# A change to a kernel

A Trainium2 kernel in raw Bass. Each change is traced through the code before it is run; then its result is given, and at the end why.

## The inputs

From the reference program:

~~~python
D_MODEL = 1024
BATCH = 1
SEQ = 256
DEPTH = 2
DEC_BATCH = 1
DEC_SEQ = 32
PAST_LEN = 512
CHUNK = 64
PLE_DIM = 256
MLA_HEADS = 8
NOPE_DIM = 64
ROPE_DIM = 32
V_DIM = 64
Q_LORA = 384
KV_LORA = 256
ROPE_THETA = 10000.0
Q_BLOCK = 128
ATTN_SCALE = (NOPE_DIM + ROPE_DIM) ** -0.5
HG_HEADS = 4
HG_DK = 128
HG_DV = 128
HG_FDIM = HG_HEADS * HG_DK
HG_IDIM = HG_HEADS * HG_DV
HG_BLOCK = 16
N_GROUPS = 4
EXPERTS_PER_GROUP = 8
N_EXPERTS = N_GROUPS * EXPERTS_PER_GROUP
TOP_K = 2
D_EXPERT = 512
MOE_BLOCK = 128
DN_ALPHA = (2 * DEPTH) ** 0.25
DN_BETA = (8 * DEPTH) ** -0.25
EPS = 1e-6
SPLITS = (Q_LORA, KV_LORA, ROPE_DIM, HG_FDIM, HG_FDIM, HG_IDIM, HG_IDIM, D_MODEL, D_MODEL)
D_IN = Q_LORA + KV_LORA + ROPE_DIM + 2 * HG_FDIM + 2 * HG_IDIM + 2 * D_MODEL
kernel_name = 'hybrid_mla_hgrn2_hmoe_stream_step'
~~~

The reference program's inputs, by name, type and shape:

~~~text
x_prompt: float32 [1, 256, 1024]
x_sample: float32 [1, 32, 1024]
p_prompt: float32 [2, 1, 256, 256]
p_sample: float32 [2, 1, 32, 256]
cache_ckv: float32 [2, 1, 512, 256]
cache_krope: float32 [2, 1, 512, 32]
state_hgrn: float32 [2, 1, 4, 128, 128]
ln0_g: float32 [1024]
ln0_b: float32 [1024]
w_in: float32 [2, 1024, 4768]
q_norm: float32 [2, 384]
w_uq: float32 [2, 384, 768]
kv_norm: float32 [2, 256]
w_uk: float32 [2, 256, 8, 64]
w_uv: float32 [2, 256, 8, 64]
hg_lb: float32 [2, 512]
hg_norm: float32 [2, 512]
w_br_a: float32 [2, 512, 1024]
w_br_b: float32 [2, 512, 1024]
w_out: float32 [2, 1024, 1024]
ln1_g: float32 [2, 1024]
ln1_b: float32 [2, 1024]
w_router_group: float32 [2, 1024, 4]
w_router_expert: float32 [2, 1024, 32]
w_e_gate: float32 [2, 32, 1024, 512]
w_e_up: float32 [2, 32, 1024, 512]
w_e_down: float32 [2, 32, 512, 1024]
w_ple: float32 [2, 256, 1024]
w_ple_gate: float32 [2, 1024, 1024]
ln2_g: float32 [2, 1024]
ln2_b: float32 [2, 1024]
~~~

## The kernel

This version passes the check below. Parts that the changes do not touch are left out, as marked.

~~~python
import numpy as np
import concourse.bass as bass
from concourse import mybir
from contextlib import ExitStack
F32 = mybir.dt.float32
I32 = mybir.dt.int32
U32 = mybir.dt.uint32
ALU = mybir.AluOpType
ACT = mybir.ActivationFunctionType
AX = mybir.AxisListType
D = 1024
SEQ, DEC, PAST = 256, 32, 512
DEPTH = 2
CHUNK = 64
HEADS, NOPE, ROPE, VDIM = 8, 64, 32, 64
QK = NOPE + ROPE
QL, KVL = 384, 256
# ... lines 18 to 21 left out
ALPHA = (2 * DEPTH) ** 0.25
# ... lines 23 to 25 left out
P = 128
NT = [128, 128, 32]
T0 = [0, 128, 256]
T = 288
# ... lines 30 to 35 stand in the diff
C_END = C_ROPE + 3 * 64
def constants():
# ... lines 38 to 56 left out
    for i in range(3):
        pos = (np.arange(P) + (T0[i] if i < 2 else PAST)).astype(np.float32)
# ... lines 59 to 62 left out
def mask_rows():
    r = np.zeros((2, 2, SEQ), np.float32)
    for i in range(2):
        r[0, i, 2 * i * CHUNK:(2 * i + 1) * CHUNK] = 1.0
# ... lines 67 to 78 stand in the diff
    out += [("pl",)]
    out += [("pg", j, h) for j in range(2) for h in range(2)]
    return out
PIECES = weight_pieces()
MOE_PIECES = [(w, h, e) for w in ("eg", "eu", "ed") for h in range(2) for e in range(QUAD)]
LAYER_PIECES = len(PIECES) + QUADS * len(MOE_PIECES)
OFF = dict(cq=(0, 384), kv=(384, 672), f=(672, 1184), q=(1184, 1696), i=(1696, 2208), g=(2208, 2720),
# ... lines 86 to 105 stand in the diff
        for h in range(HH):
            if h < HH - 1:
                j += [("E", t, h + 1, b) for b in range(SUM_BANKS[t])]
            j += [("A", t, h, b) for b in range(SUM_BANKS[t])]
# ... lines 110 to 120 stand in the diff
    j += [("pT", t) for t in range(3)]
# ... lines 122 to 140 left out
        for layer in range(DEPTH):
# ... lines 142 to 153 left out
    def number(self, key, g=0):
        return self.at[key][0] + 1 + (g * len(MOE_JOBS) if key[1] == "moe" else 0)
    def bank(self, key):
        return self.at[key][1]
    def uses(self, key, g=0):
        return self.at[key][2] + (g * self.moe_uses[self.at[key][1]] if key[1] == "moe" else 0)
class Steps:
    def __init__(self, eng, sem):
        self.eng, self.sem, self.n, self.per, self.g = eng, sem, 0, 0, None
    def step(self, ins):
        self.n += 1
        ins.then_inc(self.sem, 1)
        self.eng.wait_ge(self.sem, self.n if self.g is None else self.n + self.g * self.per)
    def enter(self, per):
        self.per, self.first = per, self.n
    def leave(self, turns):
        assert self.n - self.first == self.per, (self.n - self.first, self.per)
        self.n, self.g = self.first + turns * self.per, None
def last_use(key):
    name = key[0]
    if name in ("cq", "kv", "f", "q", "i", "g"):
# ... lines 175 to 177 left out
    if name in ("uk", "uv"):
# ... lines 179 to 185 stand in the diff
          ln0_g, ln0_b, w_in, q_norm, w_uq, kv_norm, w_uk, w_uv, hg_lb, hg_norm,
# ... lines 187 to 191 left out
    with ctx:
        def sb(name, cols, dt=F32):
            return ctx.enter_context(nc.sbuf_tensor(name, [P, cols], dt))
        def sem(name):
            return ctx.enter_context(nc.semaphore(name))
        ring = sb("ring", RING * SLOT)
        cst = sb("cst", C_END)
        x = sb("x_sb", 3 * D)[:, :].rearrange("p (t d) -> p t d", t=3)
        xT = sb("xT", 8 * T)[:, :].rearrange("p (c t) -> p c t", c=8)
        lnw = sb("lnw", 2 * D)[:, :].rearrange("p (k d) -> p k d", k=2)
# ... lines 202 to 208 left out
        def carve(start, *shape):
            n = int(np.prod(shape))
            assert start + n <= 22112
            a = arena[:, start:start + n]
            if len(shape) == 2:
                return a.rearrange("p (a b) -> p a b", a=shape[0])
            if len(shape) == 3:
                return a.rearrange("p (a b c) -> p a b c", a=shape[0], b=shape[1])
            return a
        cq = carve(0, 3, QL)
# ... lines 219 to 224 left out
        Y = 4320
# ... lines 226 to 228 left out
        ckvT = carve(Y + 3072, 2, T)
# ... lines 230 to 236 left out
        cT = carve(Y, 2, KEYS)
# ... lines 238 to 241 left out
        AT = Z + 1952
        aT = carve(AT, 4, T)
        H = AT + 1152
        lf = carve(H, 3, 512)
        hk = carve(H + 1536, 3, 512)
        hq = carve(H + 3072, 3, 512)
        hv = carve(H + 4608, 3, 512)
        hg = carve(H + 6144, 3, 512)
# ... lines 250 to 257 left out
        oT = carve(10240, 4, T)
# ... lines 259 to 266 stand in the diff
        pT = carve(3840, 2, T)
# ... lines 268 to 283 left out
        extra_w = [carve(13312 + i * SLOT, SLOT) for i in range(QUAD)]
        cst_c = cst[:, :]
# ... lines 286 to 291 stand in the diff
        suf = cst[:, C_SUF:C_SUF + P]
# ... lines 293 to 306 left out
        oss = sm[:, 96:108]
# ... lines 308 to 314 stand in the diff
        consts_in = sem("consts_in")
# ... lines 316 to 318 left out
        lnw_in = sem("lnw_in")
# ... lines 320 to 345 left out
        att_out = sem("att_out")
# ... lines 347 to 353 stand in the diff
        route_v = sem("route_v")
# ... lines 355 to 370 left out
        def job_done(eng, key, g=0):
            eng.wait_ge(matmuls_done, book.number(key, g))
        def job_read(eng, key, g=0):
            eng.wait_ge(bank_emptied[book.bank(key)], book.uses(key, g) + 1)
# ... lines 375 to 377 left out
        def emptied(ins, key):
            return ins.then_inc(bank_emptied[book.bank(key)], 1)
        def bank(key):
            return banks[book.bank(key)]
        def further_passes(eng, layer, turn, body, each_pass=None):
            eng.wait_ge(counts_out, layer + 1)
            fullest = eng.value_load(counts[0:1, 0:1], min_val=0, max_val=T)
            with eng.If(fullest > CAP):
                with eng.Fori(1, MAX_PASS) as k:
                    if each_pass:
                        each_pass()
                    with eng.Fori(0, QUADS) as g:
                        tokens = eng.value_load(counts[0:1, bass.ds(g + 1, 1)], min_val=0, max_val=T)
                        with eng.If(tokens > k * CAP):
                            body(g, eng.snap(turn))
                            eng.reg_add(turn, turn, 1)
# ... lines 394 to 399 left out
            return b[:, 0:4 * step].rearrange("p (c t) -> p c t", c=4)[:, :, 0:NT[t]]
# ... lines 401 to 407 stand in the diff
            shape[axis] = n
            return a.broadcast_to(shape)
        @block.sync
        def _(sp):
            def wait_used(n, g=0):
                layer, k = divmod(n, LAYER_PIECES)
                if k < len(PIECES):
                    job_done(sp, (layer,) + last_use(PIECES[k]))
                    return
                quad, i = divmod(k - len(PIECES), len(MOE_PIECES))
                w, h, _ = MOE_PIECES[i]
                if h == 0:
                    order = ("eg", "eu", "ed").index(w) + 1
                    sp.wait_ge(halves_used, 3 * (QUADS * layer + quad) + order + g * 3)
# ... lines 422 to 431 stand in the diff
            sp.dma_start(lnw[:, 0, :], ln0_g.partition_broadcast(P)).then_inc(ln0_in, 16)
            sp.dma_start(lnw[:, 1, :], ln0_b.partition_broadcast(P)).then_inc(ln0_in, 16)
            sp.dma_start(ident, consts[:, C_ID:C_ID + P]).then_inc(ident_in, 16)
            for layer in range(DEPTH):
                win = w_in[layer].rearrange("(p c) n -> p c n", c=8)
                for key in PIECES:
                    n = piece_number(layer, key)
                    name = key[0]
                    if n == RING // 2:
                        sp.dma_start(cst_c[:, C_ID + P:C_END], consts[:, C_ID + P:C_END]).then_inc(consts_in, 16)
                    if name in ("cq", "kv", "f", "q", "i", "g"):
                        a, b = OFF[name]
                        load(n, 4, b - a, win[:, 4 * key[1]:4 * key[1] + 4, a:b])
                    elif name in ("ga", "gb"):
# ... lines 446 to 467 left out
                with sp.Fori(0, QUADS - 1) as g:
                    for i, (w, h, e) in enumerate(MOE_PIECES):
                        src = experts[w][bass.ds(g * QUAD + (QUAD + e), 1), :, h, :].rearrange("e p n -> p e n")
                        load(first + len(MOE_PIECES) + i, 1, SLOT, src, g)
        @block.gpsimd
        def _(pool):
# ... lines 474 to 476 left out
            def load_ln(k, g_row, b_row):
                pool.wait_ge(ln_out, 3 * k)
                pool.dma_start(lnw[:, 0, :], g_row.partition_broadcast(P)).then_inc(lnw_in, 16)
                pool.dma_start(lnw[:, 1, :], b_row.partition_broadcast(P)).then_inc(lnw_in, 16)
            for layer in range(DEPTH):
# ... lines 482 to 495 left out
                for t in range(3):
                    job_read(pool, (layer, "kv", t))
                    dst = ckv_p[layer, 0, T0[t]:T0[t] + P, :] if t < 2 else ckv_s[layer, 0]
                    pool.dma_start(dst, ckv[0:NT[t], t, :]).then_inc(stored, 16)
                    pool.wait_ge(kr_out, 3 * layer + t + 1)
                    dst = krope_p[layer, 0, T0[t]:T0[t] + P, :] if t < 2 else krope_s[layer, 0]
                    pool.dma_start(dst, krp[0:NT[t], t, NOPE:QK]).then_inc(stored, 16)
# ... lines 503 to 506 left out
                job_read(pool, (layer, "aTs"))
                pool.memset(state[0][:, :, :], 0.0).then_inc(zeroed, 1)
                pool.dma_start(state[1][:, :, :], state_hgrn[layer, 0].rearrange("h k v -> k h v")).then_inc(state_in, 16)
                for i in range(2):
                    job_read(pool, (layer, "Sn", 1 + i))
                    dst = (state_p if i == 0 else state_s)[layer, 0].rearrange("h k v -> k h v")
                    pool.dma_start(dst, state[i][:, :, :]).then_inc(stored, 16)
                job_read(pool, (layer, "oT", 2))
# ... lines 515 to 521 stand in the diff
            pool.wait_ge(ln_out, 3 * (1 + 2 * DEPTH))
            for t in range(3):
                dst = y_prompt[0, T0[t]:T0[t] + P, :] if t < 2 else y_sample[0]
                pool.dma_start(dst, x[0:NT[t], t, :]).then_inc(stored, 16)
            pool.wait_ge(stored, 16 * (8 * DEPTH + 3))
        @block.tensor
        def _(pe):
            def open_bank(key, g=0):
                if book.at[key][2]:
# ... lines 531 to 538 stand in the diff
                return pe.matmul(out, lhsT, rhs, start=first, stop=last, skip_group_check=True)
            def project(layer, key, tiles, lhs, width, names, blocks=4):
                ns = [piece_number(layer, nm) for nm in names]
                for n in ns:
                    arrived(n)
                for t in tiles:
                    b = open_bank((layer,) + key + (t,))
                    k = 0
                    for n in ns:
                        w = slot(n)[:, 0:blocks * width].rearrange("p (c n) -> p c n", c=blocks)
                        for c in range(blocks):
                            first, last = k == 0, k == blocks * len(ns) - 1
                            tokens = lhs[:, k, T0[t]:T0[t] + NT[t]]
                            if t == 2 and width == 512:
                                for cols, out in cuts(b, t):
                                    ins = mm(out, tokens, w[:, c, cols], first, last)
                            else:
                                ins = mm(b[0:NT[t], 0:width], tokens, w[:, c, :], first, last)
                            k += 1
                    done(ins)
            def transposes(layer, key, parts, wait=None):
                b = open_bank((layer,) + key)
                for a, m, src in parts:
                    ins = pe.transpose(b[0:m, a:a + src.shape[0]], src, ident[0:src.shape[0], 0:src.shape[0]])
                done(ins)
            turn = pe.alloc_register("pe_turn")
            pe.reg_mov(turn, 0)
# ... lines 566 to 568 left out
            for layer in range(DEPTH):
# ... lines 570 to 573 left out
                for t in range(3):
                    for h in range(2):
# ... lines 576 to 582 stand in the diff
                    job_read(pe, (layer, "cq", t))
                    pe.wait_ge(kr_out, 3 * layer + t + 1)
                    n = NT[t]
                    transposes(layer, ("cT", t), [(c * P, P, cq[0:n, t, c:QL:3]) for c in range(3)]
                               + [(3 * P, QK, krp[0:n, t, :])])
# ... lines 588 to 594 stand in the diff
                    n = piece_number(layer, ("uq", h))
                    arrived(n)
                    w = slot(n)[:, 0:1152].rearrange("p (c n) -> p c n", c=3)
                    for t in range(3):
                        b = open_bank((layer, "uq", t, h))
                        for c in range(3):
                            ins = mm(b[0:NT[t], 0:384], cqT[:, c, T0[t]:T0[t] + NT[t]], w[:, c, :], c == 0, c == 2)
# ... lines 602 to 630 left out
                for i in range(2):
                    nkeys = P * (i + 1)
                    per = 512 // nkeys
                    for h in range(2):
                        job_read(pe, (layer, "qT", i, h))
                    for n in range(HEADS // per):
                        b = open_bank((layer, "S", i, n))
                        for k in range(per):
                            h = n * per + k
# ... lines 640 to 646 stand in the diff
                            transposes(layer, ("PT", i, kt, h),
# ... lines 648 to 662 left out
                for k in range(4):
                    transposes(layer, ("cc", k), [(c * P, P, cache[:, k, c:KVL:2]) for c in range(2)] + [(256, QK, krc[:, k, :])])
                combined("i", (2,))
# ... lines 666 to 671 stand in the diff
                b = open_bank((layer, "ql"))
# ... lines 673 to 676 left out
                for k in range(4):
                    job_read(pe, (layer, "cc", k))
                job_read(pe, (layer, "ql"))
                qs = qTs[0:QK, :, :].rearrange("p h q -> p (h q)")
                for r in range(2):
                    b = open_bank((layer, "ss", r))
                    for c in range(2):
                        mm(b[:, 0:PAST], qlatT[:, c, r * P:(r + 1) * P], cT[:, c, 0:PAST], c == 0, False)
                    done(mm(b[:, 0:PAST], qs[:, r * P:(r + 1) * P], kcT[0:QK, 0:PAST], False, True))
                b = open_bank((layer, "ss", 2))
                for r in range(2):
                    for c in range(2):
# ... lines 689 to 695 stand in the diff
                    parts = []
                    for kt in tiles:
# ... lines 698 to 704 stand in the diff
                for c in range(2):
# ... lines 706 to 709 left out
                combined("g", (2,))
                job_read(pe, (layer, "lat"))
                b = open_bank((layer, "aTs"))
# ... lines 713 to 728 left out
                def begin_tile(t):
# ... lines 730 to 732 left out
                    pe.wait_ge(lf_out, 3 * layer + t + 1)
# ... lines 734 to 741 stand in the diff
                    lo = FIRST_LEVEL[t]
# ... lines 743 to 771 left out
                    for h in range(HH):
                        c = slice(h * DK, (h + 1) * DK)
                        mm(b[0:n, c], att[0:n, h, 0:n], hv[0:n, t, c], True, False)
# ... lines 775 to 778 left out
                    for h in range(HH):
                        c = slice(h * DK, (h + 1) * DK)
                        ins = mm(b[:, c], hk[0:n, t, c], hv[0:n, t, c], True, True)
# ... lines 782 to 790 stand in the diff
                    job_read(pe, (layer, "oT", t))
# ... lines 792 to 798 stand in the diff
                    pe.wait_ge(mg_out, 6 * layer + 4 + t)
                    for h in range(2):
                        if t < 2:
                            parts = [((c % 4) * P, P, mg[:, t, c * P:(c + 1) * P]) for c in range(4 * h, 4 * h + 4)]
                        else:
                            parts = [(0, P, mg[:, t, h * P:(h + 1) * P])]
                        transposes(layer, ("mT", t, h), parts)
# ... lines 806 to 808 left out
                for t in range(3):
                    for h in range(2):
                        job_read(pe, (layer, "mT", t, h))
# ... lines 812 to 869 left out
                pe.wait_ge(sel_out, (QUADS + 1) * layer + 1)
# ... lines 871 to 875 left out
                with pe.Fori(0, QUADS) as g:
# ... lines 877 to 892 left out
                    pe.wait_ge(sel_out, (QUADS + 1) * layer + 2 + g)
# ... lines 894 to 965 left out
        def _(act):
# ... lines 967 to 976 left out
            def read_x(key_name, layer, dst):
                for t in range(3):
# ... lines 979 to 981 left out
                    src = transposed(bank(key), t, key_name == "mT")
                    emptied(act.copy(dst[:, 0:4, T0[t]:T0[t] + n], src), key)
            turn = act.alloc_register("act_turn")
# ... lines 985 to 987 left out
            for layer in range(DEPTH):
# ... lines 989 to 1008 left out
                if layer == 1:
                    act.wait_ge(lb_v, 1)
                    step(act.activation(one_mlb, ln_lb, ACT.Sigmoid, scale=-1.0))
# ... lines 1012 to 1014 left out
                    for t in range(3):
                        act.wait_ge(f_gap, t + 1)
                        w = fw[0:NT[t], t, :]
# ... lines 1018 to 1036 stand in the diff
                        job_done(act, key)
                        emptied(act.copy(q[0:NT[t], t, 384 * h:384 * h + 384], bank(key)[0:NT[t], 0:384]), key)
                for t in range(2):
                    key = (layer, "V", t)
                    job_done(act, key)
                    emptied(act.copy(val[:, t, :], bank(key)[:, :]), key)
                for t in range(2):
                    key = (layer, "qT", t, 0)
                    job_done(act, key)
                    src = bank(key)[0:QK, :].rearrange("p (h t) -> p h t", h=4)
                    emptied(act.copy(qT[0:QK, 0:4, T0[t]:T0[t] + P], src), key)
                key = (layer, "qTs")
                job_done(act, key)
                emptied(act.copy(qTs[0:QK, :, :], bank(key)[0:QK, 0:256].rearrange("p (h t) -> p h t", h=HEADS)), key)
                for i in range(2):
                    nkeys = P * (i + 1)
                    per = 512 // nkeys
                    for n in range(HEADS // per):
                        key = (layer, "S", i, n)
                        act.wait_ge(nmax, 8 * layer + 2 * i + n + 1)
                        for k in range(per):
                            h = n * per + k
# ... lines 1059 to 1065 stand in the diff
                        emptied(act.copy(probT[:, kt, 0:4, :], bank(key)[:, :].rearrange("p (h t) -> p h t", h=4)), key)
                    key = (layer, "aT", i)
                    job_done(act, key)
                    emptied(act.copy(aT[:, :, T0[i]:T0[i] + P], bank(key)[:, :].rearrange("p (c t) -> p c t", c=4)), key)
                for k in range(4):
                    key = (layer, "cc", k)
                    job_done(act, key)
                    b = bank(key)
# ... lines 1074 to 1079 stand in the diff
                new = bank((layer, "ss", 2))
                for r in range(2):
                    key = (layer, "ss", r)
# ... lines 1083 to 1086 left out
                                         bias=nb[:, r:r + 1], scale=SCALE, accum_out=psum_[:, 2 * r + 1:2 * r + 2])
                    if r == 0:
# ... lines 1089 to 1095 stand in the diff
                    if i == 0:
                        ins = act.copy(probT_s[:, 0:2, :], bank(key)[:, :].rearrange("p (k t) -> p k t", k=2))
# ... lines 1098 to 1108 stand in the diff
                def decays(t, h):
# ... lines 1110 to 1118 left out
                def begin_tile(t):
# ... lines 1120 to 1122 left out
                    emptied(act.copy(hqT[:, :, 0:n], bank(key)[:, :].rearrange("p (h t) -> p h t", h=HH)[:, :, 0:n]), key)
                    decays(t, 0)
                begin_tile(0)
                for t in range(3):
                    n = NT[t]
                    key = (layer, "suf", t)
                    job_done(act, key)
# ... lines 1130 to 1135 stand in the diff
                        c = slice(h * DK, (h + 1) * DK)
# ... lines 1137 to 1139 left out
                    o4 = oss[0:n, 4 * t:4 * t + 4]
# ... lines 1141 to 1164 stand in the diff
                    job_done(act, key)
                    src = bank(key)[:, 0:256].rearrange("p (c t) -> p c t", c=2)[:, :, 0:NT[t]]
                    emptied(act.copy(pT[:, :, T0[t]:T0[t] + NT[t]], src), key)
                layer_norm(1 + 2 * layer, (0, 1))
                for j in range(2):
                    for t in range(3):
                        w = held(t)
                        key = (layer, "pl", j, t)
                        job_done(act, key)
                        emptied(act.copy(pgate[:, t, w * j:w * j + w], bank(key)[:, 0:w]), key)
                    if j == 0:
                        layer_norm(1 + 2 * layer, (2,))
                read_x("t1", layer, xT)
# ... lines 1178 to 1210 left out
                def more(g, n):
                    for r in range(6):
                        act.wait_ge(more_matmuls, n * 9 + 1 + (0, 2, 3, 4, 5, 7)[r])
                        for e in range(QUAD):
                            src = experts[r // 2][bass.ds(g * QUAD + e, 1), :, r % 2, :].rearrange("e p n -> p (e n)")
                            act.dma_start(extra_w[e], src).then_inc(more_weights, 16)
                        if r == 2:
                            act.activation(eh[:, :], banks[3][:, :], ACT.Silu).then_inc(more_gated, 1)
# ... lines 1219 to 1227 left out
        def _(dve):
            steps = Steps(dve, vec_step)
            step = steps.step
            def layer_norm(k, t, src):
# ... lines 1232 to 1241 left out
                dve.tensor_tensor(xt, xt, lnw[0:n, 1, :], ALU.add).then_inc(ln_out, 1)
            def read_x(key_name, layer, dst):
                for t in range(3):
# ... lines 1245 to 1247 left out
                    src = transposed(bank(key), t, key_name == "mT")
# ... lines 1249 to 1257 left out
            turn = dve.alloc_register("dve_turn")
# ... lines 1259 to 1264 left out
            for layer in range(DEPTH):
# ... lines 1266 to 1290 left out
                for t in range(3):
# ... lines 1292 to 1302 left out
                    else:
                        dve.tensor_tensor(kt, kt, one_mlb[0:n, :], ALU.mult).then_inc(hk_out, 1)
# ... lines 1305 to 1340 left out
                for i in range(2):
                    nkeys = P * (i + 1)
                    per = 512 // nkeys
                    for n in range(HEADS // per):
# ... lines 1345 to 1348 left out
                        dve.tensor_scalar(nb[:, hs], mx[:, hs], -SCALE, None, ALU.mult).then_inc(nmax, 1)
                    for n in range(HEADS // per):
# ... lines 1351 to 1354 left out
                        dve.tensor_tensor(pr, pr, bcast(prec[:, hs], 2, nkeys), ALU.mult).then_inc(prob_out, 1)
# ... lines 1356 to 1365 left out
                for r in range(2):
# ... lines 1367 to 1370 left out
                    dve.tensor_scalar(nb[:, r:r + 1], mx[:, 2 * r:2 * r + 1], -SCALE, None, ALU.mult).then_inc(nmax, 1)
                for r in range(2):
# ... lines 1373 to 1380 left out
                    dve.tensor_scalar(pr, pr, prec[:, r:r + 1], None, ALU.mult).then_inc(prob_s_out, 1)
# ... lines 1382 to 1384 left out
                def products(t, h):
# ... lines 1386 to 1395 left out
                    dve.tensor_tensor(qo, d[:, 0:nl, :], bcast(hqT[:, h, 0:n], 1, nl), ALU.mult).then_inc(qh_out, 1)
                    dve.tensor_tensor(ko, d[:, 0:nl, :], bcast(hkT[:, h, 0:n], 1, nl), ALU.mult).then_inc(kh_out, 1)
# ... lines 1398 to 1406 left out
                for t in range(3):
# ... lines 1408 to 1412 left out
                    dve.tensor_tensor(hk[0:n, t, :], hk[0:n, t, :], osb[0:n, :], ALU.mult).then_inc(ksuf_out, 1)
                    for h in range(HH):
# ... lines 1415 to 1418 left out
                        for k in range(nbk):
# ... lines 1420 to 1424 left out
                            src = bank(key)[0:n, 0:nn * n].rearrange("p (l t) -> p l t", l=nn)
                            emptied(dve.tensor_tensor(a[0:n, ls, :], src, m, ALU.mult), key)
# ... lines 1427 to 1433 left out
                    for h in range(HH):
                        c = slice(h * DK, (h + 1) * DK)
                        ins = dve.scalar_tensor_tensor(osb[0:n, c], bank(key)[0:n, c], oss[0:n, 4 * t + h:4 * t + h + 1],
# ... lines 1437 to 1443 stand in the diff
                    if t == 0:
# ... lines 1445 to 1448 left out
                    for h in range(HH):
                        c = slice(h * DK, (h + 1) * DK)
                        ins = dve.scalar_tensor_tensor(st[:, h, :], st[:, h, :], bend[:, 4 * t + h:4 * t + h + 1],
                                                       bank(key)[:, c], ALU.mult, ALU.add)
                    emptied(ins, key)
                    job_read(dve, key)
# ... lines 1455 to 1476 stand in the diff
                        dve.tensor_tensor(part, part, other, ALU.add).then_inc(mg_out, 1)
                read_x("mT", layer, mT)
                for j in range(2):
                    for t in range(3):
                        key = (layer, "wo", j, t)
                        job_done(dve, key)
                        for cols, src in cuts(bank(key), t):
                            xt = x[0:NT[t], t, 512 * j + cols.start:512 * j + cols.stop]
                            ins = dve.scalar_tensor_tensor(xt, xt, ALPHA, src, ALU.mult, ALU.add)
# ... lines 1486 to 1490 left out
                for t in range(3):
# ... lines 1492 to 1513 left out
                    dve.tensor_scalar(r[:, 42:43], r[:, 24:25], -1.0, None, ALU.mult).then_inc(route_e, 1)
# ... lines 1515 to 1596 left out
                def more(g, n):
# ... lines 1598 to 1605 left out
                    dve.tensor_tensor(hid[:, :], eh[:, :], banks[4][:, :], ALU.mult).then_inc(more_read, 1)
# ... lines 1607 to 1645 left out
~~~

## The check

Each version is built for the chip and then run in the instruction-level simulator with its race detector on. The run must end, and the outputs must be finite and agree with the reference within bounds. A version can fail by a data race, a semaphore race, a deadlock, NaN or inf, wrong values, a read of memory that it has not written, or a refusal by the build. The simulator fills memory that was never written with NaN and refuses most reads of bytes that still belong to an earlier tile.

## Change 1, to the kernel above

~~~diff
--- before.py
+++ after.py
@@ -30,6 +30,7 @@
 KEYS = PAST + DEC
 LEVELS = 7
 RING, SLOT = 8, 2048
+EXTRA = 4
 QUAD, QUADS, CAP = 4, EXPERTS // 4, 32
 MAX_PASS = -(-T // CAP)
 C_ID, C_LEV, C_SUF, C_MASK, C_TRI, C_ONE, C_IOTA, C_ROPE = np.cumsum([0, 128, 1024, 128, 1024, 128, 128, 32]).tolist()
@@ -67,12 +68,13 @@
         r[1, i, (2 * i + 1) * CHUNK:(2 * i + 2) * CHUNK] = -BIG
     return r
 SUM_BANKS = [2, 2, 1]
+EARLY_GATES = [[("ga", 0, 1)], [("gb", 0, 0)], [("gb", 0, 2), ("gb", 0, 1)]]
 FIRST_LEVEL = [0, 0, 2]
 def weight_pieces():
     out = []
-    out += [(name, h) for name in ("cq", "kv", "f", "q") for h in range(2)]
+    out += [(name, h) for name in ("cq", "kv", "f", "q", "i") for h in range(2)]
     out += [("uq", 0), ("uq", 1), ("uk", 0), ("uv", 0)]
-    out += [(name, h) for name in ("i", "g") for h in range(2)]
+    out += [("g", 0), ("g", 1)]
     for j in range(2):
         out += [("ga", j, 0), ("ga", j, 1), ("gb", j, 0), ("gb", j, 1), ("bra", j), ("brb", j)]
     out += [("wo", j, h) for j in range(2) for h in range(2)]
@@ -86,20 +88,19 @@
            ga=(2720, 3744), gb=(3744, 4768))
 def tensor_jobs():
     j = [("tx", t, h) for t in range(3) for h in range(2)]
-    for name in ("cq", "kv", "f"):
+    for name in ("cq", "kv", "f", "q"):
         j += [(name, t) for t in range(3)]
-    j += [("cT", t) for t in range(3)] + [("kvT", t) for t in range(3)]
-    j += [("q", t) for t in range(3)]
+    j += [("cT", t) for t in range(3)] + [("kvT", t) for t in range(3)] + [("i", 0)]
     j += [("uq", t, h) for h in range(2) for t in range(3)]
     j += [("kT", i) for i in range(4)] + [("V", t) for t in range(2)]
     j += [("qT", t, h) for t in range(2) for h in range(2)] + [("qTs",)]
     for i in range(2):
-        j += [("S", i, n) for n in range(2 + 2 * i)] + [("i", i)]
+        j += [("S", i, n) for n in range(2 + 2 * i)] + [("i", 1) if i == 0 else ("g", 0)]
         j += [("PT", i, kt, h) for kt in range(i + 1) for h in range(2)]
         j += [("aT", i)]
-    j += [("cc", k) for k in range(4)] + [("i", 2)] + [("wuT", i) for i in range(4)] + [("ql",)]
-    j += [("ss", 0), ("ss", 1), ("ss", 2), ("g", 0)] + [("PTs", i) for i in range(3)]
-    j += [("g", 1), ("lat",), ("g", 2), ("aTs",)]
+    j += [("cc", k) for k in range(4)] + [("i", 2)] + [("wuT", i) for i in range(4)] + [("g", 1), ("ql",)]
+    j += [("ss", 0), ("ss", 1), ("ss", 2), ("ga", 0, 0)] + [("PTs", i) for i in range(3)]
+    j += [("ga", 0, 2), ("lat",), ("g", 2), ("aTs",)]
     j += [("hq", 0), ("hk", 0), ("E", 0, 0, 0), ("E", 0, 0, 1)]
     for t in range(3):
         j += [("suf", t)]
@@ -110,11 +111,7 @@
         j += [("o", t), ("Sn", t)]
         if t < 2:
             j += [("hq", t + 1), ("hk", t + 1)] + [("E", t + 1, 0, b) for b in range(SUM_BANKS[t + 1])]
-        j += [("ga", 0, t)]
-        if t == 2:
-            j += [("gb", 0, 0)]
-        j += [("oT", t)]
-    j += [("gb", 0, 1), ("gb", 0, 2)]
+        j += EARLY_GATES[t] + [("oT", t)]
     j += [(w, 0, t) for w in ("bra", "brb") for t in range(3)]
     j += [(w, 1, t) for w in ("ga", "gb", "bra", "brb") for t in range(3)]
     j += [("mT", t, h) for t in range(3) for h in range(2)]
@@ -179,7 +176,25 @@
         return ("aTs",)
     if name == "pl":
         return ("pl", 1, 2)
+    if name in ("ga", "gb") and key[1] == 0:
+        return (name, 0, 1)
     return (name, key[1], 2)
+def place_pieces():
+    slots, fills, before = [], [], []
+    count, last = [0] * (RING + EXTRA), [None] * (RING + EXTRA)
+    for layer in range(DEPTH):
+        start = len(PIECES) * layer
+        order = [(start + k) % RING for k in range(len(PIECES))]
+        turn = list(range(RING, RING + EXTRA)) + [(start + len(PIECES) + k) % RING for k in range(RING)]
+        order += turn * (QUADS * len(MOE_PIECES) // len(turn))
+        for i in order:
+            slots.append(i)
+            fills.append(count[i])
+            before.append(last[i])
+            count[i] += 1
+            last[i] = len(slots) - 1
+    return slots, fills, before
+SLOT_OF, FILLS, BEFORE = place_pieces()
 def piece_number(layer, key):
     return layer * LAYER_PIECES + PIECES.index(key)
 def build(nc, x_prompt, x_sample, p_prompt, p_sample, cache_ckv, cache_krope, state_hgrn,
@@ -259,8 +274,11 @@
         state = [carve(11392, HH, DK), carve(11904, HH, DK)]
         att = carve(12416, HH, 128)
         mg = carve(H, 3, D)
-        gate_a = [lnw.rearrange("p k d -> p (k d)")[:, 0:1536].rearrange("p (t n) -> p t n", t=3), carve(H + 3072, 3, 512)]
-        gate_b = carve(H + 4608, 3, 512)
+        early = lnw.rearrange("p k d -> p (k d)")
+        gate_a = [[early[:, 0:512], early[:, 512:1024], early[:, 1024:1536]]]
+        gate_a += [[carve(H + 3072 + 512 * t, 512) for t in range(3)]]
+        gate_b = [[early[:, 1536:2048], None, early[:, 1536 - P:1536]]]
+        gate_b += [[carve(H + 4608 + 512 * t, 512) for t in range(3)]]
         mT = xT
         acc = carve(0, 3, D)
         pin = carve(3072, 3, PLE)
@@ -286,6 +304,7 @@
         counts = sb("counts", 16, I32)
         rtmp = sb('rtmp', HEADS * 64)[:, :].rearrange('p (h c) -> p h c', h=HEADS)
         lbtmp = rtmp[:, :, :].rearrange('p h c -> p (h c)')
+        gate_b[0][1] = lbtmp
         ident = cst[:, C_ID:C_ID + P]
         levs = cst[:, C_LEV:C_LEV + 1024].rearrange("p (l t) -> p l t", l=8)
         maskc = cst[:, C_MASK:C_MASK + 1024].rearrange("p (l t) -> p l t", l=8)
@@ -308,7 +327,7 @@
         mvs = sm[:, 108:114]
         bend = sm[:, 116:128]
         banks = [ctx.enter_context(nc.psum_tensor(f"bank{b}", [P, 512], F32)) for b in range(BANKS)]
-        ring_full = [sem(f"ring_full{i}") for i in range(RING)]
+        ring_full = [sem(f"ring_full{i}") for i in range(RING + EXTRA)]
         halves_used = sem("halves_used")
         matmuls_done = sem("matmuls_done")
         bank_emptied = [sem(f"bank_emptied{b}") for b in range(BANKS)]
@@ -347,7 +366,8 @@
         ksuf_out = sem("ksuf_out")
         o_sq = sem("o_sq")
         o_out = sem("o_out")
-        first_gate = sem("first_gate")
+        early_gates = sem("early_gates")
+        out_gates = sem("out_gates")
         mg_out = sem("mg_out")
         x_mix = sem("x_mix")
         route_e = sem("route_e")
@@ -401,7 +421,8 @@
         def held(t):
             return 512 if t < 2 else P
         def slot(n):
-            return ring[:, (n % RING) * SLOT:(n % RING + 1) * SLOT]
+            i = SLOT_OF[n]
+            return ring[:, i * SLOT:(i + 1) * SLOT] if i < RING else extra_w[i - RING]
         def bcast(ap, axis, n):
             a = ap.unsqueeze(axis)
             shape = list(a.shape)
@@ -422,10 +443,12 @@
                 else:
                     job_done(sp, (layer, "moe") + dict(eg=("G",), eu=("U",), ed=("Y", 1))[w], g + quad)
             def load(n, c, cols, src, g=0):
-                if n >= RING:
-                    wait_used(n - RING, g)
+                if SLOT_OF[n] >= RING and n % LAYER_PIECES < len(PIECES) + EXTRA:
+                    job_done(sp, (n // LAYER_PIECES, "mT", 2, 1))
+                elif BEFORE[n] is not None:
+                    wait_used(BEFORE[n], g)
                 dst = slot(n)[:, 0:c * cols].rearrange("p (c n) -> p c n", c=c)
-                sp.dma_start(dst, src).then_inc(ring_full[n % RING], 16)
+                sp.dma_start(dst, src).then_inc(ring_full[SLOT_OF[n]], 16)
             for t in range(3):
                 src = x_prompt[0, T0[t]:T0[t] + P, :] if t < 2 else x_sample[0]
                 sp.dma_start(x[0:NT[t], t, :], src).then_inc(x_in, 16)
@@ -515,7 +538,7 @@
                 for t in range(3):
                     src = p_prompt[layer, 0, T0[t]:T0[t] + P, :] if t < 2 else p_sample[layer, 0]
                     pool.dma_start(pin[0:NT[t], t, :], src).then_inc(ple_in, 16)
-                job_read(pool, (layer, "bra", 0, 2))
+                pool.wait_ge(mg_out, 6 * layer + 3)
                 load_ln(1 + 2 * layer, ln1_g[layer], ln1_b[layer])
                 load_ln(2 + 2 * layer, ln2_g[layer], ln2_b[layer])
                 pool.wait_ge(stored, 16 * 8 * (layer + 1))
@@ -531,8 +554,8 @@
                     pe.wait_ge(bank_emptied[book.bank(key)], book.uses(key, g))
                 return bank(key)
             def arrived(n, g=0):
-                per = len(MOE_PIECES) // RING
-                pe.wait_ge(ring_full[n % RING], 16 * (n // RING + 1) + g * (16 * per))
+                per = len(MOE_PIECES) // (RING + EXTRA)
+                pe.wait_ge(ring_full[SLOT_OF[n]], 16 * (FILLS[n] + 1) + g * (16 * per))
             def done(ins, n=1):
                 return ins.then_inc(matmuls_done, n)
             def mm(out, lhsT, rhs, first, last):
@@ -576,7 +599,9 @@
                         job_read(pe, (layer, "tx", t, h))
                 def combined(name, tiles=range(3)):
                     project(layer, (name,), tiles, xT, OFF[name][1] - OFF[name][0], [(name, 0), (name, 1)])
-                for name in ("cq", "kv", "f"):
+                def gate(name, j, tiles):
+                    project(layer, (name, j), tiles, xT, 512, [(name, j, 0), (name, j, 1)])
+                for name in ("cq", "kv", "f", "q"):
                     combined(name)
                 pe.wait_ge(consts_in, 16)
                 for t in range(3):
@@ -588,7 +613,7 @@
                 for t in range(3):
                     job_read(pe, (layer, "kv", t))
                     transposes(layer, ("kvT", t), [(c * P, P, ckv[0:NT[t], t, c:KVL:2]) for c in range(2)])
-                combined("q")
+                combined("i", (0,))
                 for t in range(3):
                     job_read(pe, (layer, "cT", t))
                 for h in range(2):
@@ -640,7 +665,7 @@
                             ins = mm(b[:, k * nkeys:(k + 1) * nkeys], qT[0:QK + 2, h, T0[i]:T0[i] + P],
                                      kT[0:QK + 2, h, 0:nkeys], True, True)
                         done(ins)
-                    combined("i", (i,))
+                    combined(*(("i", (1,)) if i == 0 else ("g", (0,))))
                     pe.wait_ge(prob_out, 6 * layer + (2 if i == 0 else 6))
                     for kt in range(i + 1):
                         for h in range(2):
@@ -666,6 +691,7 @@
                 for i in range(4):
                     transposes(layer, ("wuT", i), [((2 * (h % 2) + c) * P, NOPE, wk[:, c, h * NOPE:(h + 1) * NOPE])
                                                    for h in (2 * i, 2 * i + 1) for c in range(2)])
+                combined("g", (1,))
                 for i in range(4):
                     job_read(pe, (layer, "wuT", i))
                 job_read(pe, (layer, "qTs"))
@@ -689,7 +715,7 @@
                         mm(b[:, r * DEC:(r + 1) * DEC], qlatT[:, c, r * P:(r + 1) * P], ckvT[:, c, T0[2]:T], c == 0, False)
                     ins = mm(b[:, r * DEC:(r + 1) * DEC], qs[:, r * P:(r + 1) * P], kcT[0:QK, PAST:KEYS], False, True)
                 done(ins)
-                combined("g", (0,))
+                gate("ga", 0, (0,))
                 pe.wait_ge(prob_s_out, 2 * (layer + 1))
                 for i in range(3):
                     tiles = (2 * i, 2 * i + 1) if i < 2 else (4,)
@@ -698,7 +724,7 @@
                         n = min(P, KEYS - kt * P)
                         parts += [((kt % 2) * 256 + r * P, n, prob_s[:, r, kt * P:kt * P + n]) for r in range(2)]
                     transposes(layer, ("PTs", i), parts)
-                combined("g", (1,))
+                gate("ga", 0, (2,))
                 for i in range(3):
                     job_read(pe, (layer, "PTs", i))
                 b = open_bank((layer, "lat"))
@@ -734,8 +760,6 @@
                     transposes(layer, ("hq", t), [(h * P, DK, hq[0:n, t, h * DK:(h + 1) * DK]) for h in range(HH)])
                     transposes(layer, ("hk", t), [(h * P, DK, hk[0:n, t, h * DK:(h + 1) * DK]) for h in range(HH)])
                     sums(t, 0)
-                def gate(name, j, tiles):
-                    project(layer, (name, j), tiles, xT, 512, [(name, j, 0), (name, j, 1)])
                 begin_tile(0)
                 for t in range(3):
                     n = NT[t]
@@ -782,9 +806,8 @@
                     done(ins)
                     if t < 2:
                         begin_tile(t + 1)
-                    gate("ga", 0, (t,))
-                    if t == 2:
-                        gate("gb", 0, (0,))
+                    for name, j, k in EARLY_GATES[t]:
+                        gate(name, j, (k,))
                     pe.wait_ge(o_out, 3 * layer + t + 1)
                     transposes(layer, ("oT", t), [(h * P, P, osb[0:n, h * DK:(h + 1) * DK]) for h in range(HH)])
                 for t in range(3):
@@ -792,7 +815,7 @@
                 for j in range(2):
                     if j == 1:
                         gate("ga", 1, range(3))
-                    gate("gb", j, range(3) if j else (1, 2))
+                        gate("gb", 1, range(3))
                     project(layer, ("bra", j), range(3), aT, 512, [("bra", j)])
                     project(layer, ("brb", j), range(3), oT, 512, [("brb", j)])
                 for t in range(3):
@@ -1018,19 +1041,24 @@
                         step(act.activation(w, w, ACT.Abs))
                         step(act.activation(w, w, ACT.Exp, scale=-1.0))
                         act.activation(w, w, ACT.Ln, bias=1.0).then_inc(f_add, 1)
-                for t in range(3):
-                    key = (layer, "kvT", t)
-                    job_done(act, key)
-                    src = bank(key)[:, 0:256].rearrange("p (c t) -> p c t", c=2)[:, :, 0:NT[t]]
-                    emptied(act.copy(ckvT[:, :, T0[t]:T0[t] + NT[t]], src), key)
                 def projected(name, dst, t, func):
                     key = (layer, name, t)
                     job_done(act, key)
                     for cols, z in cuts(bank(key), t):
                         ins = act.activation(dst[0:NT[t], t, cols], z, func)
                     emptied(ins, key)
+                def early_gate(name, t):
+                    key, w = (layer, name, 0, t), held(t)
+                    job_done(act, key)
+                    emptied(act.copy(dict(ga=gate_a, gb=gate_b)[name][0][t][:, 0:w], bank(key)[:, 0:w]), key)
                 for t in range(3):
                     projected("q", hq, t, ACT.Silu)
+                for t in range(3):
+                    key = (layer, "kvT", t)
+                    job_done(act, key)
+                    src = bank(key)[:, 0:256].rearrange("p (c t) -> p c t", c=2)[:, :, 0:NT[t]]
+                    emptied(act.copy(ckvT[:, :, T0[t]:T0[t] + NT[t]], src), key)
+                projected("i", hv, 0, ACT.Copy)
                 for h in range(2):
                     for t in range(3):
                         key = (layer, "uq", t, h)
@@ -1059,7 +1087,7 @@
                             ins = act.activation(prob[:, h, 0:nkeys], bank(key)[:, k * nkeys:(k + 1) * nkeys], ACT.Exp,
                                                  bias=nb[:, h:h + 1], scale=SCALE, accum_out=psum_[:, h:h + 1])
                         emptied(ins, key)
-                    projected("i", hv, i, ACT.Copy)
+                    projected(*(("i", hv, 1) if i == 0 else ("g", hg, 0)), ACT.Copy)
                     for kt in range(i + 1):
                         key = (layer, "PT", i, kt, 0)
                         job_done(act, key)
@@ -1074,6 +1102,7 @@
                     act.copy(cT[:, :, k * P:(k + 1) * P], b[:, 0:256].rearrange("p (c t) -> p c t", c=2))
                     emptied(act.copy(kcT[0:QK, k * P:(k + 1) * P], b[0:QK, 256:384]), key)
                 projected("i", hv, 2, ACT.Copy)
+                projected("g", hg, 1, ACT.Copy)
                 key = (layer, "ql")
                 job_done(act, key)
                 emptied(act.copy(qlatT[:, :, :], bank(key)[:, :].rearrange("p (c t) -> p c t", c=2)), key)
@@ -1089,7 +1118,7 @@
                         ins.then_inc(smax_s, 1)
                     else:
                         emptied(ins, (layer, "ss", 2))
-                projected("g", hg, 0, ACT.Silu)
+                early_gate("ga", 0)
                 for i in (0, 2):
                     key = (layer, "PTs", i)
                     job_done(act, key)
@@ -1098,11 +1127,11 @@
                     else:
                         ins = act.copy(probT_s[0:DEC, 4, :], bank(key)[0:DEC, 0:256])
                     emptied(ins, key)
-                projected("g", hg, 1, ACT.Silu)
+                early_gate("ga", 2)
                 key = (layer, "lat")
                 job_done(act, key)
                 emptied(act.copy(latT[:, :, :], bank(key)[:, :].rearrange("p (c t) -> p c t", c=2)), key)
-                projected("g", hg, 2, ACT.Silu)
+                projected("g", hg, 2, ACT.Copy)
                 key = (layer, "aTs")
                 job_done(act, key)
                 emptied(act.copy(aT[:, :, T0[2]:T], bank(key)[:, 0:128].rearrange("p (c t) -> p c t", c=4)), key)
@@ -1130,6 +1159,11 @@
                     emptied(act.activation(osb[0:n, :], bank(key)[0:n, :], ACT.Exp), key)
                     for h in range(1, HH):
                         decays(t, h)
+                    if t == 0:
+                        for k in range(3):
+                            z = hg[0:NT[k], k, :]
+                            job_read(act, (layer, "g", k))
+                            act.activation(z, z, ACT.Silu).then_inc(out_gates, 1)
                     key = (layer, "o", t)
                     job_done(act, key)
                     for h in range(HH):
@@ -1141,24 +1175,22 @@
                     rstd(o4, o4, 1.0 / DK, n, o_sq)
                     if t < 2:
                         begin_tile(t + 1)
-                    key = (layer, "ga", 0, t)
-                    job_done(act, key)
-                    emptied(act.copy(gate_a[0][:, t, 0:held(t)], bank(key)[:, 0:held(t)]), key)
+                    for name, _, k in EARLY_GATES[t]:
+                        early_gate(name, k)
                     key = (layer, "oT", t)
                     job_done(act, key)
                     emptied(act.copy(oT[:, :, T0[t]:T0[t] + n], bank(key)[:, :].rearrange("p (h t) -> p h t", h=HH)[:, :, 0:n]), key)
-                for t in range(3):
-                    z = gate_a[0][:, t, 0:held(t)]
-                    job_read(act, (layer, "ga", 0, t))
-                    act.activation(z, z, ACT.Sigmoid).then_inc(first_gate, 1)
-                for j, name, dst in ((0, "gb", gate_b), (1, "ga", gate_a[1]), (1, "gb", gate_b)):
+                for name, dst in (("ga", gate_a), ("gb", gate_b)):
+                    for t in range(3):
+                        z = dst[0][t][:, 0:held(t)]
+                        job_read(act, (layer, name, 0, t))
+                        act.activation(z, z, ACT.Sigmoid).then_inc(early_gates, 1)
+                for name, dst in (("ga", gate_a), ("gb", gate_b)):
                     for t in range(3):
                         w = held(t)
-                        key = (layer, name, j, t)
-                        if j == 1 and name == "gb":
-                            act.wait_ge(mg_out, 6 * layer + t + 1)
+                        key = (layer, name, 1, t)
                         job_done(act, key)
-                        emptied(act.activation(dst[:, t, 0:w], bank(key)[:, 0:w], ACT.Sigmoid), key)
+                        emptied(act.activation(dst[1][t][:, 0:w], bank(key)[:, 0:w], ACT.Sigmoid), key)
                 read_x("mT", layer, mT)
                 for t in range(3):
                     key = (layer, "pT", t)
@@ -1437,7 +1469,7 @@
                                                        hn_row[0:n, c], ALU.mult, ALU.mult)
                     emptied(ins, key)
                     job_read(dve, key)
-                    job_read(dve, (layer, "g", t))
+                    dve.wait_ge(out_gates, 3 * layer + t + 1)
                     dve.tensor_tensor(osb[0:n, :], osb[0:n, :], hg[0:n, t, :], ALU.mult).then_inc(o_out, 1)
                     key = (layer, "Sn", t)
                     job_done(dve, key)
@@ -1455,22 +1487,24 @@
                     if t < 2:
                         job_read(dve, (layer, "hq", t + 1))
                         products(t + 1, 0)
+                def gate_ready(name, j, t):
+                    if j == 0:
+                        dve.wait_ge(early_gates, 6 * layer + ("ga", "gb").index(name) * 3 + t + 1)
+                    else:
+                        job_read(dve, (layer, name, j, t))
                 for j in range(2):
                     for t in range(3):
                         w = held(t)
                         part = mg[:, t, w * j:w * j + w]
                         key = (layer, "bra", j, t)
-                        if j == 0:
-                            dve.wait_ge(first_gate, 3 * layer + t + 1)
-                        else:
-                            job_read(dve, (layer, "ga", j, t))
+                        gate_ready("ga", j, t)
                         job_done(dve, key)
-                        emptied(dve.tensor_tensor(part, gate_a[j][:, t, 0:w], bank(key)[:, 0:w], ALU.mult), key)
+                        emptied(dve.tensor_tensor(part, gate_a[j][t][:, 0:w], bank(key)[:, 0:w], ALU.mult), key)
                     for t in range(3):
                         w = held(t)
-                        part, other = mg[:, t, w * j:w * j + w], gate_b[:, t, 0:w]
+                        part, other = mg[:, t, w * j:w * j + w], gate_b[j][t][:, 0:w]
                         key = (layer, "brb", j, t)
-                        job_read(dve, (layer, "gb", j, t))
+                        gate_ready("gb", j, t)
                         job_done(dve, key)
                         emptied(dve.tensor_tensor(other, other, bank(key)[:, 0:w], ALU.mult), key)
                         job_read(dve, key)
~~~

### Trace

1. The diff in order.
   - `EXTRA = 4`: four more weight slots.
   - Orders: `EARLY_GATES`, `weight_pieces` (`i` ahead of `uq`, `g` after `uv`) and `tensor_jobs` (`q`, `i`, `g`, `ga`, `gb` earlier).
   - `last_use`: `ga`/`gb` of j=0 end at tile 1. `place_pieces`: `SLOT_OF`, `FILLS`, `BEFORE`.
   - `gate_a`, `gate_b`: j=0 in `lnw` and `lbtmp`, j=1 at H+3072 and H+4608.
   - Semaphores: 12 `ring_full`; `early_gates` and `out_gates` replace `first_gate`.
   - `slot`, `load`, `arrived`: table lookups; slots 8 to 11 are `extra_w`.
   - Pool: the LN load waits on `mg_out`.
   - PE and ACT: the new job order; `g` copied raw, Silu later in place; early gates copied, Sigmoid later in place.
   - DVE: waits on `out_gates` and, through `gate_ready`, on `early_gates`.

2. Slot numbers. The listed pieces are cq 0-1, kv 2-3, f 4-5, q 6-7, i 8-9, uq 10-11, uk 12, uv 13, g 14-15, ga0 16-17, gb0 18-19, bra0 20, brb0 21, ga1 22-23, gb1 24-25, bra1 26, brb1 27, wo 28-31, pl 32, pg 33-36. So `len(PIECES)` is 37, and `MOE_PIECES` is 24. `turn` has 12 entries and `QUADS * 24 // 12` is 16 turns, 192 pieces, so the tables have 229 entries per layer. Each quad is exactly two turns, hence quad 1's slots hold for every loop trip. In layer 0 the last ring slot is (37+7)%8 = 4; layer 1 starts at 37%8 = 5. The rotation continues.

3. Can a ring load wait for a use that lies after the job that needs the piece? `BEFORE` is n-8 among these pieces. i waits on cq, uq on kv, uk and uv on f, g on q: all those projections come earlier. ga0 waits on i, whose last tile ("i", 2) precedes ("ga", 0, 0). gb0 waits on uq; bra0 and brb0 on uk and uv. The visible uses of those end at attention. ga1 waits on g, whose tile 2 precedes `aTs`. gb1 waits on ga0: its jobs run 0, 2, 1, and `last_use` names tile 1. bra1 and brb1 wait on gb0, whose jobs also run 0, 2, 1. No cycle here.

4. MoE refills. In a quad, pieces 0-3 use the extras (eg h0), 4-11 the ring (eg h1, eu h0), 12-15 the extras (eu h1), 16-23 the ring (ed).
   - Piece 12 waits on piece 0, `halves_used` order 1; 16 on 4, job G; 20 on 8, order 2.
   - The next quad's 0 waits on 12, job U; its 4 on 16, order 3; its 8 on 20, job Y1.
   - In `sp.Fori(0, QUADS - 1)` at g=0, piece 0 of quad 1 waits on quad 0's piece 12, while piece 12 waits on quad 1's piece 0. At g=3 and g=6 the same waits move by 3 and 6 quads through `quad + g` or `g * 3`.
   - `arrived` adds `16 * per` with per = 24//12 = 2, and each slot is indeed filled twice per quad. Layer 0 extra slot 8: quad 0's first piece needs 16, the second 32, quad 7's last 256; layer 1 begins at 272 through `FILLS`.
   
   A refill waits for a matmul that itself waited for arrival, so two fills of one slot are never in flight together. The Trainium skill's DMA page warns about two transfers sharing one semaphore; this ordering excludes it.

5. Do the extra slots destroy live arena data? They cover 13312 to 21504, which takes in much of the H region. The first four MoE loads wait for `("mT", 2, 1)`. PE issues it after `mg_out` 6 of the layer, which follows all gate reads on DVE, and after the earlier transposes of `mg`. The Trainium skill says matmuls start and complete in program order. `acc`, `pin` and `pT` lie below 4416, `oT` and the states below 12416. `pgate` and the MoE scratch are in left-out lines, so their place is not shown. In layer 1 the same wait follows layer 0's expert use and further passes. In `more`, ACT's loads wait on `more_matmuls`, at least 1 for n=0; its increments are in left-out lines.

6. `lnw`. Tile gates ga 0, 1, 2 sit at 0, 512, 1024 (128 columns used of the last); gb 0 at 1536 to 2048; gb 2 at 1408 to 1536. None overlap. Could a gate copy beat the last LN read? That LN feeds `tx`, `xT`, the projections and then the gate matmul, which ACT awaits with `job_done`. Could the next LN load beat the gates? Pool waits `mg_out >= 6 * layer + 3`; the third increment is DVE's final j=0 add, after the `other` products. The old `bra` wait would have missed gb, and the new one covers it.

7. gb tile 1 goes to `lbtmp`, an alias of `rtmp`, 8*64 = 512 columns, enough. ACT writes it at t=2, after attention, and DVE reads it before any next-layer rope. The rope and lower-bound lines are left out. Nothing printed uses `rtmp` between that write and that read.

8. In-place Sigmoid and Silu. Does ACT read its own copy too early? Each has `job_read(act, ...)` on the bank increment of the copy, the last one of the cuts for `g` tile 2. `early_gates` gets six per layer in the order ga 0-2, gb 0-2; `gate_ready` asks 6*layer + 3*index + t + 1, so gb tile 1 in layer 1 asks 11. `out_gates` gets three per layer in tile order and DVE asks 3*layer + t + 1. ACT issues the Silu before waiting for ("o", 0), and DVE's product comes after o, so no cycle arises.

9. i=0 runs S, i1, PT, aT; i=1 runs S, g0, PT, aT. Then cc, i2, wuT, g1, ql; ss, ga0, PTs, ga2, lat, g2, aTs; then ga1, gb0 and gb2, gb1 before the three `oT` jobs. PE and ACT follow all of it. ga0 stands before PE's `prob_s_out` wait, and ACT's score exponentials precede its ga0 copy. j=1 runs ga, gb, bra, brb on PE and in the list. `job_done` numbers therefore match.

10. Earlier writes to `hq`, `hv` and `hg`. Do they hit attention buffers? `hq` and `hv` were already written during attention. `hg` tile 0 now lands during prompt attention rather than after the scores. Its range is H+6144 to H+7680, above `aT` and apart from `lf` to `hv`; the printed attention carves besides `aT` lie below AT. Some carves are left out, so an alias there is not shown either way.

11. j=1 gates. `gate_a[1]` covers H+3072 to H+4608, the old `hq`; `gate_b[1]` H+4608 to H+6144, the old `hv`. Their PE readers (hq transposes, o and Sn) precede the j=1 gate matmuls. `mg` ends at H+3072, so the removed `mg_out` wait on ACT guarded only the shared gb buffer, which is now split in two.

12. Operands: ACT reads PSUM and writes SBUF in fp32, DVE has one PSUM input per product, and the DMA targets are SBUF. `extra_w` already existed, so SBUF does not grow; semaphores grow by five.

13. No printed line yields a fault. The riskiest access is SP's load into `extra_w` over the live H region, closed by `job_done(sp, (n // LAYER_PIECES, "mT", 2, 1))`. What remains are left-out carves and uses of `rtmp`. The forecast is that it passes.

Verdict before the run: it passes the check (chance of passing: 82 in 100).

### Result

The version passed the check.

## Why change 1 passed

A near version failed with a data race:

~~~text
RaceCondition: Single-core race (core 0)
WRITE(lnw) without proper synchronization with prior op READ(lnw) which is DVE instruction #237, but this WRITE is only synchronized with DVE instructions through #236. The current op is SDMA packets on SWDGE queue 0 (qPoolDynamic) engines 0,1,2,3,4,5,6,7,8,9,10,11,12,13,14,15 (#36 on engine 0).
Prior Instruction I-6657 : DVE TensorTensor wait:S[bank_emptied3]>=19 out=[dt.float32@arena_set+16480:[[22112, 128], [1, 128]]] in=[dt.float32@arena_set+16480:[[22112, 128], [1, 128]], dt.float32@lnw_set+1408:[[2048, 128], [1, 128]]] op=AluOpType.add  update:S[mg_out]++1
[cut]
~~~

From that version to this one:

~~~diff
--- before.py
+++ after.py
@@ -539,5 +539,5 @@
                     src = p_prompt[layer, 0, T0[t]:T0[t] + P, :] if t < 2 else p_sample[layer, 0]
                     pool.dma_start(pin[0:NT[t], t, :], src).then_inc(ple_in, 16)
-                job_read(pool, (layer, "brb", 0, 2))
+                pool.wait_ge(mg_out, 6 * layer + 3)
                 load_ln(1 + 2 * layer, ln1_g[layer], ln1_b[layer])
                 load_ln(2 + 2 * layer, ln2_g[layer], ln2_b[layer])
~~~

The easiest place to break is `lnw`, which now holds five of the six first-half gates until DVE has used them, after which Pool overwrites it with the next layer-norm rows. `gate_b[0][2]` is `early[:, 1536 - P:1536]`, columns 1408 to 1536. DVE multiplies it in place by the `brb` bank, and that instruction carries `emptied`. Only afterwards does `dve.tensor_tensor(part, part, other, ALU.add).then_inc(mg_out, 1)` read it once more.

The near version waited with `job_read(pool, (layer, "brb", 0, 2))`, which is met when the product empties the bank. The message names exactly the next instruction: DVE #237, an add reading `lnw_set+1408` and updating `mg_out`, while Pool's DMA was ordered only through #236.

This version has `pool.wait_ge(mg_out, 6 * layer + 3)`. Each layer makes six increments, and the third is the j=0 add of tile 2, the last reader of `lnw`. The old kernel's `bra` wait sufficed because only `gate_a[0]` lay in `lnw` there, and the `bra` product is its last reader.

The deciding rule comes from the code and the message: an emptied PSUM bank does not show that a later SBUF read has finished.

On a chip. No chip run of this version is shown, and a pass in the simulator leaves that open.

The trace in hindsight. The forecast was right. Step 6 decided it: "the third increment is DVE's final j=0 add, after the `other` products". Recounted, that is 6*layer+3, and the near version's message confirms that add as the last reader of `lnw`.

Step 13 ranked the `extra_w` load as riskiest; its guard also holds, though the run shown broke at `lnw`.

Steps 5, 7 and 10 rested partly on left-out lines (`pgate`, the uses of `rtmp`, the attention carves, the `more_matmuls` increments). The pass settles those doubts for the simulator only, and only on the paths that this run took. Step 5 left out that the extra slots also cover nearly all of `aT`: the message puts tile 2 of `mg` at 16480, so H is 14432 and `aT` begins at 13280. Its last PE reads, for `bra` j=1, precede `("mT", 2, 1)`.

To carry over. When a change parks data in a buffer that a later DMA refills, find the last instruction that reads that buffer and check that the refill waits on an increment that shows that instruction complete, such as its own, not on the emptying of a PSUM bank one instruction earlier.
